# A change to a kernel

A Trainium2 kernel in Tile. Each change is traced through the code before it is run; then its result is given, and at the end why.

## The inputs

From the reference program:

~~~python
D_MODEL = 2048
BATCH = 1
SEQ = 256
DEPTH = 2
GRID_W = 64
CTX_LEN = 256
N_MIXERS = 2
N_HEADS = 16
HEAD_DIM = D_MODEL // N_HEADS
WIN_H = 8
WIN_W = 16
CHUNK = 128
N_GROUPS = 16
GROUP_DIM = D_MODEL // N_GROUPS
D_FF = -(-(8 * D_MODEL) // (3 * 256)) * 256
N_NA = (DEPTH + 1) // 2
N_GM = DEPTH // 2
ALPHA = (2 * DEPTH) ** 0.25
BETA = (8 * DEPTH) ** -0.25
LN_EPS = 1e-5
kernel_name = "hybrid_natten_gmlp_deepnorm_dit"
_drawn_inputs = setup_inputs
def setup_inputs(seed: int = 0) -> dict:
    key = jax.random.key(seed)
    ks = jax.random.split(key, 19)
    nrm = jax.random.normal
    f32 = jnp.float32
    D = D_MODEL
    return {
        "x": nrm(ks[0], (BATCH, SEQ, D), f32),
        "c": nrm(ks[1], (BATCH, D), f32),
        "ctx": nrm(ks[2], (BATCH, CTX_LEN, D), f32),
        "c_ctx": nrm(ks[3], (D,), f32),
        "ada_w": nrm(ks[4], (DEPTH, D, 6 * D), f32) * D ** -0.5,
        "ada_b": nrm(ks[5], (DEPTH, 6 * D), f32) * 0.01,
        "ln_g": 1.0 + 0.02 * nrm(ks[6], (DEPTH, 2, D), f32),
        "ln_b": 0.02 * nrm(ks[7], (DEPTH, 2, D), f32),
        "na_w_qkv": nrm(ks[8], (N_NA, D, 3 * D), f32) * D ** -0.5,
        "na_w_o": nrm(ks[9], (N_NA, D, D), f32) * (D ** -0.5 * BETA),
        "na_rpb": 0.1 * nrm(ks[10], (N_NA, N_HEADS, 2 * WIN_H - 1, 2 * WIN_W - 1), f32),
        "gm_w_in": nrm(ks[11], (N_GM, D, 2 * D), f32) * D ** -0.5,
        "gm_ln_g": 1.0 + 0.02 * nrm(ks[12], (N_GM, D), f32),
        "gm_ln_b": 0.02 * nrm(ks[13], (N_GM, D), f32),
        "gm_w_s": nrm(ks[14], (N_GM, N_GROUPS, CHUNK, CHUNK), f32) * CHUNK ** -0.5,
        "gm_b_s": 0.02 * nrm(ks[15], (N_GM, N_GROUPS, CHUNK), f32),
        "gm_w_out": nrm(ks[16], (N_GM, D, D), f32) * (D ** -0.5 * BETA),
        "ffn_w_in": nrm(ks[17], (DEPTH, D, 2 * D_FF), f32) * D ** -0.5,
        "ffn_w_out": nrm(ks[18], (DEPTH, D_FF, D), f32) * (D_FF ** -0.5 * BETA),
    }
def setup_inputs(seed=0):
    import zlib
    import numpy as np
    out = dict(_drawn_inputs(seed))
    spreads = {}
    factors = {'ada_b': 6.031, 'na_rpb': 8.0, 'gm_ln_g': 8.0, 'gm_ln_b': 8.0, 'gm_b_s': 8.0}
    for name, (base, spread) in spreads.items():
        noise = np.random.default_rng([zlib.crc32(name.encode()), seed]).standard_normal(out[name].shape)
        drawn = base * np.exp(spread * noise) if base else spread * noise
        out[name] = __import__('jax').numpy.asarray(drawn.astype(out[name].dtype))
    for name, factor in factors.items():
        out[name] = (out[name] * factor).astype(out[name].dtype)
    return out
~~~

## The kernel

This version passes the check below.

~~~python
from contextlib import ExitStack
from functools import partial
import numpy as np
import concourse.bass as bass
import concourse.tile as tile
from concourse import mybir
from concourse.bass_isa import ReduceOp
from concourse._compat import with_exitstack
F32 = mybir.dt.float32
F32R = mybir.dt.float32r
BF16 = mybir.dt.bfloat16
AF = mybir.ActivationFunctionType
ALU = mybir.AluOpType
AX = mybir.AxisListType
PSUM = bass.MemoryType.PSUM
P = 128
D = 2048
NT = 256
KT = D // P
NB = D // 512
DFF = 5632
FT = DFF // P
FB = DFF // 512
NH = 16
GW = 64
ROWS = NT // GW
WIN_H = 8
WIN_W = 16
ALPHA = 4 ** 0.25
EPS = 1e-5
SCALE = P ** -0.5
MASKED = -1e30
SH1, SC1, G1, SH2, SC2, G2 = range(6)
SUM_AT = {(0, G1): 2.5}
HK0 = 3
RAW = 4
ADA = 6
FETCH = 5
SCRATCH = 4096
BUSY = 0.3
DVE0 = 4
W0 = HK0 * P + 512
EARLY = tuple((3 + 4 * g + h, h, 4 * g) for g in range(3) for h in range(4))
EN = 4
EARLY_END = {HK0 + h: 12 for h in range(4)}
@with_exitstack
def hybrid_kernel(ctx: ExitStack, tc: tile.TileContext, i, out):
    nc = tc.nc
    V, S, T = nc.vector, nc.scalar, nc.tensor
    outer = ctx.enter_context(tc.tile_pool(name="outer", bufs=1))
    c_col = outer.tile([P, KT, 2], F32, tag="ccol", name="c_col")
    tc.keep_in_program_order(nc.sync.dma_start(c_col, i["c_col"]))
    badj = outer.tile([P, 2, 6, KT], F32, tag="badj", name="badj")
    ident = outer.tile([P, P], F32, tag="ident", name="ident")
    eps_t = outer.tile([P, 1], F32, tag="eps", name="eps_t")
    nc.gpsimd.memset(eps_t, EPS)
    warm = outer.tile([P, 1], F32, tag="warm", name="warm")
    tc.keep_in_program_order(S.activation(warm, eps_t, AF.Silu))
    lncol = outer.tile([P, 4, 2, KT], F32, tag="lncol", name="lncol")
    cols = outer.tile([P, 2, 6, KT], F32, tag="cols", name="cols")
    cols2 = outer.tile([P, 2, 6, KT], F32, tag="cols2", name="cols2")
    gate = {}
    def load(src, name):
        r = outer.tile([P, 1024], F32, tag="ada", name=name, bufs=ADA)
        tc.keep_in_program_order(nc.scalar.dma_start(r, src))
        return r
    def spread(dst, src):
        nc.sync.dma_start(dst[0:1, :], src[None, :])
        nc.gpsimd.partition_broadcast(dst, dst[0:1, :])
    def pin(ins):
        return tc.keep_in_program_order(ins)
    def mm3(ps, sh, sl, mh, ml, first, last, keep=lambda ins: ins):
        keep(T.matmul(ps, sh, mh, start=first, stop=False))
        keep(T.matmul(ps, sh, ml, start=False, stop=False))
        keep(T.matmul(ps, sl, mh, start=False, stop=last))
    def split_into(hi, lo, src):
        S.copy(hi, src)
        V.tensor_tensor(lo, src, hi.bitcast(F32), ALU.subtract)
    queue, ready = [], []
    pos = {"n": 0, "bufs": 2, "wide": None, "pin": True}
    def enqueue(src, name, widths=(1024, 1024), extra=False):
        off = 0
        for n, w in enumerate(widths):
            queue.append((src[:, off : off + w], f"{name}_{off}", w, n if extra else None))
            off += w
    def prefetch(k):
        while len(ready) < k and queue:
            src, name, n, at = queue.pop(0)
            raw = outer.tile([P, 1024], F32, tag="raw", name=f"r{name}", bufs=RAW)
            (pin if pos["pin"] else lambda ins: ins)(nc.sync.dma_start(raw[:, :n], src))
            if at is not None:
                hi, lo = pos["extra"][:, 2 * at, :], pos["extra"][:, 2 * at + 1, :]
                split_into(hi, lo, raw)
                ready.append((hi, lo))
                continue
            m = pos["n"]
            pos["n"] += 1
            if pos["wide"] is not None and m % 5 > 2:
                pool, tag, bufs = pos["wide"], "B", 2
            else:
                pool, tag, bufs = outer, "A", 3
            hi = pool.tile([P, 1024], F32R, tag="hi" + tag, name=f"h{name}", bufs=bufs)
            lo = pool.tile([P, 1024], F32R, tag="lo" + tag, name=f"l{name}", bufs=bufs)
            split_into(hi[:, :n], lo[:, :n], raw[:, :n])
            ready.append((hi, lo))
    def piece():
        prefetch(1)
        got = ready.pop(0)
        prefetch(pos["bufs"] - 1)
        return got
    def take(k):
        prefetch(k)
        got = ready[:k]
        del ready[:k]
        return got
    loaded = {}
    def dot_task(layer, t, nt, half):
        key = (layer, t, nt, half)
        def fetch():
            src = i["ada_t"][dot_index(layer, t, nt)]
            loaded[key] = load(src[:, half * 1024 : (half + 1) * 1024], f"ad{layer}{t}{nt}{half}")
        def run():
            r = loaded.pop(key)
            o = (cols2 if half else cols)[:, layer, t, :]
            pin(V.scalar_tensor_tensor(
                r, r, 1.0, c_bc[:, half * 1024 : (half + 1) * 1024], ALU.mult, ALU.mult,
                accum_out=o[:, nt : nt + 1],
            ))
            if nt == KT - 1 and half:
                o = cols[:, layer, t, :]
                V.tensor_tensor(o, o, cols2[:, layer, t, :], ALU.add)
                V.tensor_tensor(o, o, badj[:, layer, t, :], ALU.add)
        return [(layer, t), 0.5, run, fetch]
    def gate_task(layer, t, kt, half):
        key = (layer, t, kt, half)
        sl = slice(half * 1024, (half + 1) * 1024)
        def fetch():
            if kt == 0 and half == 0:
                g = outer.tile([P, D], F32, tag="gate", name=f"gate{layer}{t}")
                gate[(layer, t)] = g
                nc.gpsimd.memset(g, 0.0)
                nc.gpsimd.dma_start(g[0:1, :], i["ada_b_row"][layer, t : t + 1, :])
            loaded[key] = load(i["ada_g"][gate_index(layer, t, kt)][:, sl], f"ag{layer}{t}{kt}{half}")
        def run():
            g = gate[(layer, t)][:, sl]
            pin(V.scalar_tensor_tensor(g, loaded.pop(key), c_col[:, kt, 0:1], g, ALU.mult, ALU.add))
        return [(layer, t), 0.5, run, fetch]
    def act_split(src, name, at=None):
        if at is not None:
            split_into(at[0], at[1], src)
            return at
        gh = outer.tile([P, NT], F32R, tag="gh", name=f"gh{name}", bufs=4)
        gl = outer.tile([P, NT], F32R, tag="gl", name=f"gl{name}", bufs=4)
        split_into(gh, gl, src)
        return gh, gl
    def sum_task(layer, t):
        def run():
            g = gate[(layer, t)]
            nc.gpsimd.partition_all_reduce(g, g, P, ReduceOp.add)
        return [(layer, t), SUM_AT.get((layer, t), 0.5), run, None]
    tasks, side = [], []
    state = {"credit": 0.0, "rate": 0.0}
    def fetch_ahead():
        for t in tasks[:FETCH]:
            if t[3]:
                t[3]()
                t[3] = None
    def add_tasks(layer, *ts):
        for t in ts:
            if t in (G1, G2):
                tasks.extend(gate_task(layer, t, k, e) for k in range(KT) for e in range(2))
                tasks.append(sum_task(layer, t))
            else:
                tasks.extend(dot_task(layer, t, k, e) for k in range(KT) for e in range(2))
    def pop_task():
        fetch_ahead()
        tasks.pop(0)[2]()
        fetch_ahead()
    def tick(n=1.0):
        fetch_ahead()
        if side:
            side.pop(0)()
            n *= BUSY
        state["credit"] += n * state["rate"] if tasks else 0.0
        while tasks and state["credit"] >= tasks[0][1]:
            state["credit"] -= tasks[0][1]
            pop_task()
        if not tasks:
            state["credit"] = 0.0
    def need(*keys):
        while any(t[0] in keys for t in tasks):
            pop_task()
    def pace(units):
        state["rate"] = sum(t[1] for t in tasks) / units
    for kt in range(KT):
        enqueue(i["w_kv0"][kt], f"kv{kt}", (W0,))
        for at, h, k0 in EARLY:
            if at == kt:
                enqueue(i["w_k"][h][:, k0 * P : (k0 + EN) * P], f"we{h}_{k0}", (EN * P,))
    V_AT_Q = {3 + 4 * g: g + 1 for g in range(3)}
    for h in range(NH):
        if h in EARLY_END:
            enqueue(i["w_k"][h - HK0][:, EARLY_END[h] * P :], f"wk{h}", ((KT - EARLY_END[h]) * P,))
        elif h >= HK0:
            enqueue(i["w_k"][h - HK0], f"wk{h}")
        enqueue(i["w_q"][h], f"wq{h}")
        if h in V_AT_Q:
            for kg in range(4):
                enqueue(i["w_v"][V_AT_Q[h] - 1, kg], f"wv{h}_{kg}")
    def enqueue_out(w, kts, name):
        for nh in range(2):
            for k2 in range(kts // 2):
                enqueue(w[nh, k2], f"{name}{nh}_{k2}", extra=nh == 1 and k2 == kts // 2 - 1)
    def enqueue_ffn(layer):
        for part in range(2):
            for kg in range(4):
                enqueue(i["w_in_t"][layer, part, 0, kg], f"wt{layer}{part}{kg}", extra=part == 0 and kg == 2)
        for fb in range(1, FB):
            for part in range(2):
                for kg in range(4):
                    enqueue(i["w_in_t"][layer, part, fb, kg], f"wf{layer}{part}{fb}{kg}")
        enqueue_out(i["w_out"][layer], FT, f"wd{layer}")
    enqueue_out(i["w_o"], KT, "wo")
    enqueue_ffn(0)
    for nb in (4, 5, 6, 7, 0, 1, 2, 3):
        for kg in range(4):
            enqueue(i["w_gin"][nb, kg], f"wg{nb}{kg}", extra=nb == 4 and kg == 2)
    enqueue_out(i["w_gout"], KT, "wgo")
    enqueue_ffn(1)
    oT = outer.tile([P, NH, NT], F32, tag="xT", name="oT")
    with tc.tile_pool(name="attnX", bufs=1) as px, ExitStack() as late:
        ah = px.tile([P, KT, 512], F32R, tag="ah", name="ah")
        al = px.tile([P, KT, 512], F32R, tag="al", name="al")
        kh, kl, vt = {}, {}, {}
        early = {}
        def put_k(h, ps):
            if h in EARLY_END:
                V.tensor_tensor(early[h], ps, early[h], ALU.add)
                ps = early[h]
            kh[h] = pa.tile([P, 512], F32R, tag="kh", name=f"kh{h}", bufs=3)
            kl[h] = pa.tile([P, 512], F32R, tag="kl", name=f"kl{h}", bufs=3)
            split_into(kh[h], kl[h], ps)
        def put_v(g, tb, ps):
            if tb == 0:
                vt[g] = pa.tile([P, 4, 512], F32, tag="v", name=f"v{g}")
            S.copy(vt[g][:, tb, :], ps)
        stp = ExitStack()
        stp_pool = stp.enter_context(tc.tile_pool(name="stp", bufs=1, space=PSUM))
        with tc.tile_pool(name="st", bufs=1) as st:
            slots = [(st, "ada", 3)] * 3 + [(outer, "gate", 1)]
            def load_st(src, name, n):
                pool, tag, bufs = slots[n % 4]
                r = pool.tile([P, 2048], F32, tag=tag, name=name, bufs=bufs)
                pin(nc.sync.dma_start(r, src))
                return r
            held = {}
            def fetch(kt):
                for t in range(2):
                    src = i["ada_s"][kt - DVE0] if t and kt >= DVE0 else i["ada_p"][kt, t]
                    held[kt, t] = load_st(src, f"ap{kt}{t}", 2 * kt + t)
                load_x(kt)
            zero = st.tile([P, 512], F32, tag="zero", name="zero")
            nc.gpsimd.memset(zero, 0.0)
            c_pad = st.tile([P, KT, 32], F32, tag="cpad", name="c_pad")
            nc.gpsimd.memset(c_pad, 0.0)
            sel = st.tile([P, 2], F32, tag="sel", name="sel")
            pin(nc.scalar.dma_start(sel, i["sel"]))
            pin(nc.scalar.dma_start(badj[:, 0], i["ada_b_col"][:, 0]))
            pin(S.activation(c_pad[:, :, 0:2], c_col, AF.Silu))
            pin(S.activation(c_col, c_col, AF.Silu))
            mod = st.tile([P, 2, KT, 2], F32, tag="mod", name="mod")
            kps = [stp_pool.tile([P, 512], F32, tag=f"k{h}", name=f"kps{h}") for h in range(HK0)]
            vps = [stp_pool.tile([P, 512], F32, tag=f"v{b}", name=f"vps{b}") for b in range(4)]
            xt = {}
            c_bc = outer.tile([P, D], F32, tag="cbc", name="c_bc")
            cc_bc = oT[:, 0 : D // NT, :].rearrange("p a b -> p (a b)")
            dps = {}
            raw_c = st.tile([P, KT, 2], F32, tag="rawc", name="raw_c")
            def dot_dve(kt, t):
                r = held.pop((kt, t))
                junk = outer.tile([P, D], BF16, tag="ada", name=f"junk{kt}", bufs=ADA)
                for n, (o, bc) in enumerate(((junk, cc_bc), (r, c_bc))):
                    V.scalar_tensor_tensor(
                        o, r, 1.0, bc, ALU.mult, ALU.mult, accum_out=raw_c[:, kt, 1 - n : 2 - n]
                    )
                V.tensor_scalar(mod[:, 1, kt, :], raw_c[:, kt, :], badj[:, 0, SH1, kt : kt + 1], None, ALU.add)
            def dot(kt, t):
                if t and kt >= DVE0:
                    return dot_dve(kt, t)
                if t == 0:
                    dps[kt] = stp_pool.tile([P, 512], F32, tag="a", name=f"aps{kt}")
                r = held.pop((kt, t))
                for kk in range(KT):
                    g = 32 * (kk % 4)
                    pin(T.matmul(
                        dps[kt][g : g + 32, t * P : (t + 1) * P], c_pad[:, kk, :], r[:, kk * P : (kk + 1) * P],
                        start=kk < 4, stop=kk >= KT - 4, tile_position=(0, g),
                    ))
            def gather(kt):
                ps = dps.pop(kt)
                ts = 1 if kt >= DVE0 else 2
                row = st.tile([P, 2 * P], F32, tag="row", name=f"row{kt}", bufs=1)
                S.copy(row[:, 0 : ts * P], ps[:, 0 : ts * P])
                o = ps[:, 256:260].rearrange("p (t b) -> p t b", t=2)
                for t in range(ts):
                    pin(T.matmul(o[:, t, :], row[:, t * P : (t + 1) * P], sel, start=True, stop=True))
                for t, ada in enumerate((SC1, SH1)[:ts]):
                    V.tensor_scalar(mod[:, t, kt, :], o[:, t, :], badj[:, 0, ada, kt : kt + 1], None, ALU.add)
            def load_x(kt):
                xt[kt] = st.tile([P, 512], F32, tag="xt", name=f"xt{kt}", bufs=3)
                pin(nc.sync.dma_start(xt[kt], i["xcT"][kt]))
            def modulate(kt):
                tmp = st.tile([P, 512], F32, tag="tmp", name=f"tmp{kt}", bufs=2)
                for b in range(2):
                    sl = slice(b * 256, (b + 1) * 256)
                    S.activation(
                        tmp[:, sl], xt[kt][:, sl], AF.Identity,
                        bias=mod[:, 1, kt, b : b + 1], scale=mod[:, 0, kt, b : b + 1],
                    )
                split_into(ah[:, kt, :], al[:, kt, :], tmp)
            for n, bc in enumerate((c_bc, cc_bc)):
                pin(nc.scalar.dma_start(bc[0:1, :], i["c_rows"][n][None, :]))
                nc.gpsimd.partition_broadcast(bc, bc[0:1, :])
            for t in (SC1, SC2):
                V.tensor_scalar(badj[:, 0, t, :], badj[:, 0, t, :], 1.0, None, ALU.add)
            def heat(n, width):
                for _ in range(n):
                    pin(T.matmul(vps[3][:, :width], zero[:, :P], zero[:, :width], start=True, stop=True))
            heat(2, 512)
            heat(1, 256)
            fetch(0)
            prefetch(1)
            fetch(1)
            for t in range(2):
                dot(0, t)
                heat(1, 256 - 128 * t)
            gather(0)
            heat(3, 256)
            modulate(0)
            for kt in range(KT):
                hi, lo = piece()
                first, last = kt == 0, kt == KT - 1
                def keys(h):
                    c = slice(h * P, (h + 1) * P)
                    mm3(kps[h], hi[:, c], lo[:, c], ah[:, kt, :], al[:, kt, :], first, last, pin)
                def values(b):
                    c, tb = slice(HK0 * P, W0), slice(b * P, (b + 1) * P)
                    mm3(vps[b], ah[:, kt, tb], al[:, kt, tb], hi[:, c], lo[:, c], first, last, pin)
                def dots(k):
                    if k < KT:
                        if k > 2:
                            fetch(k)
                        for t in range(2):
                            dot(k, t)
                def rows(k):
                    if k < KT:
                        gather(k)
                ahead = kt + 2 if kt > 1 else kt + 1
                keys(0)
                if kt == 2:
                    rows(3)
                    modulate(3)
                keys(1)
                keys(2)
                dots(ahead)
                values(0)
                values(1)
                rows(ahead)
                values(2)
                values(3)
                if kt == 0:
                    modulate(1)
                    for bc in (c_bc, cc_bc):
                        pin(S.activation(bc, bc, AF.Silu))
                    fetch(2)
                if kt == 1:
                    modulate(2)
                    dots(3)
                    pos["bufs"], pos["pin"] = 3, False
                for at, h, k0 in EARLY:
                    if at == kt:
                        h += HK0
                        hi, lo = piece()
                        ps = stp_pool.tile([P, 512], F32, tag="a", name=f"eps{h}{k0}")
                        for j in range(EN):
                            c = slice(j * P, (j + 1) * P)
                            mm3(ps, hi[:, c], lo[:, c], ah[:, k0 + j, :], al[:, k0 + j, :], j == 0, j == EN - 1, pin)
                        if h in early:
                            V.tensor_tensor(early[h], ps, early[h], ALU.add)
                        else:
                            free = NH - 2 * (h - HK0 + 1)
                            early[h] = oT[:, free : free + 2, :].rearrange("p a b -> p (a b)")
                            V.tensor_copy(early[h], ps)
                if 2 < kt and kt + 1 < KT:
                    modulate(kt + 1)
            nc.sync.dma_start(lncol, i["ln_col"])
            nc.sync.dma_start(ident, i["ident"])
            nc.sync.dma_start(badj[:, 1], i["ada_b_col"][:, 1])
            for t in (SC1, SC2):
                V.tensor_scalar(badj[:, 1, t, :], badj[:, 1, t, :], 1.0, None, ALU.add)
        pa = late.enter_context(tc.tile_pool(name="attnA", bufs=1))
        for h in range(HK0):
            put_k(h, kps[h])
        for b in range(4):
            put_v(0, b, vps[b])
        stp.close()
        mp = ctx.enter_context(tc.tile_pool(name="mp", bufs=1, space=PSUM))
        def acc_tile(name):
            return mp.tile([P, 512], F32, tag="acc", name=name, bufs=4)
        def s_tile(name):
            return mp.tile([P, 512], F32, tag="s", name=name, bufs=2)
        def t_tile(name):
            return mp.tile([P, 512], F32, tag="t", name=name, bufs=2)
        add_tasks(0, SH2, SC2, G1)
        pace(126)
        pend = []
        with tc.tile_pool(name="attnB", bufs=1) as pb:
            qh, ql = {}, {}
            def advance():
                stage = pend.pop(0)
                if stage:
                    stage()
            def unit(n=1.0):
                tick(n)
                if pend:
                    advance()
            def proj_q(h):
                ps = acc_tile(f"qps{h}")
                for half in range(2):
                    hi, lo = piece()
                    for kk in range(8):
                        kt = half * 8 + kk
                        c = slice(kk * P, (kk + 1) * P)
                        mm3(ps[:, 0:NT], hi[:, c], lo[:, c], ah[:, kt, 0:NT], al[:, kt, 0:NT], kt == 0, kt == KT - 1)
                    if half == 0:
                        unit()
                qh[h] = pb.tile([P, NT], F32R, tag="qh", name=f"qh{h}", bufs=2)
                ql[h] = pb.tile([P, NT], F32R, tag="ql", name=f"ql{h}", bufs=2)
                S.activation(qh[h], ps[:, 0:NT], AF.Copy, scale=SCALE)
                V.scalar_tensor_tensor(
                    ql[h], ps[:, 0:NT], SCALE, qh[h].bitcast(F32), ALU.mult, ALU.subtract
                )
                unit()
                pend.extend(attention(h))
            def proj_k(h):
                ps = acc_tile(f"kps{h}")
                k0 = EARLY_END.get(h, 0)
                for k1 in range(k0, KT, 8):
                    hi, lo = piece()
                    for kt in range(k1, min(k1 + 8, KT)):
                        c = slice((kt - k1) * P, (kt - k1 + 1) * P)
                        mm3(ps, hi[:, c], lo[:, c], ah[:, kt, :], al[:, kt, :], kt == k0, kt == KT - 1)
                    unit(2.0)
                put_k(h, ps)
            def proj_v(g):
                ps = [acc_tile(f"vps{g}{b}") for b in range(4)]
                for k2 in range(8):
                    hi, lo = piece()
                    for kk in range(2):
                        kt = k2 * 2 + kk
                        c = slice(kk * 512, (kk + 1) * 512)
                        for b in range(4):
                            tb = slice(b * P, (b + 1) * P)
                            mm3(ps[b], ah[:, kt, tb], al[:, kt, tb], hi[:, c], lo[:, c], kt == 0, kt == KT - 1)
                    unit(2.0)
                for b in range(4):
                    put_v(g, b, ps[b])
            def attention(h):
                pr, pt = [], []
                def scores():
                    bias = pb.tile([P, 6 * GW], F32, tag="bias", name=f"bias{h}", bufs=2)
                    nc.sync.dma_start(bias, i["bias"][h])
                    for qb in range(2):
                        ps = s_tile(f"s{h}{qb}")
                        qs = slice(qb * P, (qb + 1) * P)
                        mm3(ps, qh[h][:, qs], ql[h][:, qs], kh[h], kl[h], True, True)
                        off = (1 - qb) * 2 * GW
                        V.tensor_tensor(ps[:, 0:NT], ps[:, 0:NT], bias[:, off : off + NT], ALU.add)
                        nm = pb.tile([P, 1], F32, tag="nm", name=f"nm{h}{qb}", bufs=4)
                        V.tensor_reduce(nm, ps, AX.X, ALU.max, negate=True)
                        sm = pb.tile([P, 1], F32, tag="sm", name=f"sm{h}{qb}", bufs=4)
                        p = pb.tile([P, 512], F32, tag="p", name=f"p{h}{qb}", bufs=2)
                        S.activation(p, ps, AF.Exp, bias=nm, accum_out=sm)
                        V.reciprocal(sm, sm)
                        S.activation(p, p, AF.Copy, scale=sm)
                        pr.append(p)
                def transpose():
                    for g2 in range(2):
                        ps = t_tile(f"pt{h}{g2}")
                        for j in range(2):
                            kb = g2 * 2 + j
                            for qb in range(2):
                                c0 = j * NT + qb * P
                                T.transpose(ps[:, c0 : c0 + P], pr[qb][:, kb * P : (kb + 1) * P], ident)
                        th = pb.tile([P, 512], F32R, tag="th", name=f"th{h}{g2}", bufs=2)
                        tl = pb.tile([P, 512], F32R, tag="tl", name=f"tl{h}{g2}", bufs=2)
                        split_into(th, tl, ps)
                        pt.append((th, tl))
                def values():
                    g, c = h // 4, (h % 4) * P
                    vh = pb.tile([P, 4, P], F32R, tag="vh", name=f"vh{h}")
                    vl = pb.tile([P, 4, P], F32R, tag="vl", name=f"vl{h}")
                    split_into(vh, vl, vt[g][:, :, c : c + P])
                    ps = t_tile(f"o{h}")
                    for kb in range(4):
                        th, tl = pt[kb // 2]
                        ks = slice((kb % 2) * NT, (kb % 2 + 1) * NT)
                        mm3(ps[:, 0:NT], vh[:, kb, :], vl[:, kb, :], th[:, ks], tl[:, ks], kb == 0, kb == 3)
                    S.copy(oT[:, h, :], ps[:, 0:NT])
                return [scores, None, transpose, values]
            for h in range(NH):
                if h >= HK0:
                    proj_k(h)
                proj_q(h)
                if h in V_AT_Q:
                    while len(pend) > 8:
                        advance()
                    proj_v(V_AT_Q[h])
            while pend:
                advance()
    need((0, SH2), (0, SC2))
    main = ctx.enter_context(tc.tile_pool(name="main", bufs=1))
    pos["wide"] = main
    pos["bufs"] = 5
    h_t = main.tile([P, 2, D], F32, tag="h", name="h_t")
    main.tile([P, 32], F32, tag="pad", name="pad_main")
    nc.sync.dma_start(h_t, i["x_tok"])
    def act_tiles(name):
        return (
            main.tile([P, KT, NT], F32R, tag="acth", name=name + "h"),
            main.tile([P, KT, NT], F32R, tag="actl", name=name + "l"),
        )
    def stats_tile(name):
        return main.tile([P, 2, NB, 6], F32, tag="st", name=f"st{name}", bufs=2)
    def residual(ps, b, nb, g, st, name):
        sl = slice(nb * 512, (nb + 1) * 512)
        tmp = main.tile([P, 512], F32, tag="tmp", name=f"y{name}{b}{nb}", bufs=2)
        V.tensor_tensor(tmp, ps, g[:, sl], ALU.mult)
        V.scalar_tensor_tensor(h_t[:, b, sl], h_t[:, b, sl], ALPHA, tmp, ALU.mult, ALU.add)
        V.bn_stats(st[:, b, nb, :], h_t[:, b, sl])
    def moments(b, st, name):
        mv = main.tile([P, 2], F32, tag="mv", name=f"mv{name}{b}", bufs=2)
        V.bn_aggr(mv, st[:, b].rearrange("p a s -> p (a s)"))
        rs = main.tile([P, 2], F32, tag="rs", name=f"rs{name}{b}", bufs=2)
        S.activation(rs[:, 0:1], mv[:, 1:2], AF.Sqrt, bias=eps_t)
        V.reciprocal(rs[:, 0:1], rs[:, 0:1])
        if name == "out":
            return mv, rs
        V.scalar_tensor_tensor(rs[:, 1:2], mv[:, 0:1], -1.0, rs[:, 0:1], ALU.mult, ALU.mult)
        return mv, rs
    def preload_sqrt(st):
        S.activation(warm, st[:, 0, 0, 0:1], AF.Sqrt)
    def normalise(t3, b, nb, rs):
        sl = slice(nb * 512, (nb + 1) * 512)
        V.tensor_scalar(t3[:, b, sl], t3[:, b, sl], rs[:, 0:1], rs[:, 1:2], ALU.mult, ALU.add)
    def affine_tasks(t3, src, name, rs=None):
        rows = {}
        def run(nb, b):
            def go():
                if b == 0:
                    rows[nb] = [main.tile([P, 512], F32, tag="zt", name=f"lr{name}{nb}{n}", bufs=2) for n in range(2)]
                    for n in range(2):
                        spread(rows[nb][n], src[n, nb * 512 : (nb + 1) * 512])
                sl = slice(nb * 512, (nb + 1) * 512)
                if rs:
                    normalise(t3, b, nb, rs[b])
                V.tensor_tensor(t3[:, b, sl], t3[:, b, sl], rows[nb][0], ALU.mult)
                V.tensor_tensor(t3[:, b, sl], t3[:, b, sl], rows[nb][1], ALU.add)
            return go
        side.extend(run(nb, b) for nb in range(NB) for b in range(2))
    class Modulated:
        def __init__(self, ln, layer, tsh, tsc, name):
            self.name = name
            self.ca = main.tile([P, KT], F32, tag="ca", name=f"ca{name}", bufs=2)
            self.cb = main.tile([P, KT], F32, tag="cb", name=f"cb{name}", bufs=2)
            V.tensor_tensor(self.ca, lncol[:, ln, 0, :], cols[:, layer, tsc, :], ALU.mult)
            V.tensor_tensor(self.cb, lncol[:, ln, 1, :], cols[:, layer, tsc, :], ALU.mult)
            V.tensor_tensor(self.cb, self.cb, cols[:, layer, tsh, :], ALU.add)
            self.xh = self.xl = None
            self.rs = {}
        def part(self, b, q):
            name, ca, cb = self.name, self.ca, self.cb
            tb = slice(b * P, (b + 1) * P)
            if q % 2:
                sl = slice(q * 512, (q + 1) * 512)
                S.activation(h_t[:, b, sl], h_t[:, b, sl], AF.Identity, bias=self.rs[b][:, 1:2], scale=self.rs[b][:, 0:1])
            else:
                normalise(h_t, b, q, self.rs[b])
            ps = t_tile(f"zt{name}{b}{q}")
            for j in range(4):
                kt = 4 * q + j
                T.transpose(ps[:, j * P : (j + 1) * P], h_t[:, b, kt * P : (kt + 1) * P], ident)
            tmp = main.tile([P, 4, P], F32, tag="zt", name=f"zs{name}{b}{q}", bufs=2)
            for j in range(4):
                kt = 4 * q + j
                src = ps[:, j * P : (j + 1) * P]
                if j or q % 2 == 0:
                    S.activation(tmp[:, j, :], src, AF.Identity, bias=cb[:, kt : kt + 1], scale=ca[:, kt : kt + 1])
                else:
                    V.tensor_scalar(tmp[:, j, :], src, ca[:, kt : kt + 1], cb[:, kt : kt + 1], ALU.mult, ALU.add)
            ks = slice(4 * q, 4 * q + 4)
            split_into(self.xh[:, ks, tb], self.xl[:, ks, tb], tmp)
        def first(self, b, st):
            if b == 0:
                self.xh, self.xl = act_tiles(self.name)
            self.rs[b] = moments(b, st, self.name)[1]
            for q in range(2):
                self.part(b, q)
        def rest(self):
            for b in range(2):
                for q in range(2, 4):
                    self.part(b, q)
    START = 4
    HOLD = 4
    LAST = 7
    QUIET = 2
    AHEAD = 400
    def project_out(kts, src, key, name, finish, extra, last=False):
        st = stats_tile(name)
        hold = LAST if last else HOLD
        for nh in range(2):
            if nh == 0:
                ps = [[acc_tile(f"po{name}{nh}{n}{b}") for b in range(2)] for n in range(2)]
            else:
                ps = [[s_tile(f"po{name}{nh}0{b}") for b in range(2)]]
                ps.append([acc_tile(f"po{name}{nh}1{b}") for b in range(2)])
            def products(kt, x, w, n, b):
                c, tb = slice(n * 512, (n + 1) * 512), slice(b * P, (b + 1) * P)
                mm3(ps[n][b], x[0][:, tb], x[1][:, tb], w[0][:, c], w[1][:, c], kt == 0, kt == kts - 1)
            def fetch(kt, n):
                xs = []
                for k in range(n):
                    at = None
                    if k >= START:
                        if k % 2 == 0:
                            e = outer.tile([P, 4, NT], F32R, tag="ada", name=f"e{name}{k}", bufs=ADA)
                        at = e[:, 2 * (k % 2), :], e[:, 2 * (k % 2) + 1, :]
                    xs.append(act_split(src(kt + k), f"{name}{nh}_{kt + k}", at))
                return xs, take(n)
            k0 = 0
            if nh == 1:
                xs, ws = fetch(0, START)
                for n in range(2):
                    for j in range(START):
                        for b in range(2):
                            products(j, xs[j], ws[j], n, b)
                preload_sqrt(st)
                k0 = START
            k1 = kts - hold if nh == 1 else kts
            for kt in range(k0, k1):
                if nh == 1 and kt == max(k1 - 9, k0):
                    pos["extra"] = extra()
                w = piece() if nh == 0 or kt < k1 - START else take(1)[0]
                x = act_split(src(kt), f"{name}{nh}_{kt}")
                for n in range(2):
                    for b in range(2):
                        products(kt, x, w, n, b)
                if nh == 0 or kt < k1 - QUIET:
                    tick()
            if nh == 0:
                need(key)
                g = gate[key]
                for n in range(2):
                    for b in range(2):
                        residual(ps[n][b], b, n, g, st, name)
            else:
                xs, ws = fetch(k1, hold)
                for b in range(2):
                    for n in range(2):
                        for j in range(hold):
                            products(k1 + j, xs[j], ws[j], n, b)
                        with tc.high_priority(AHEAD):
                            residual(ps[n][b], b, 2 + n, g, st, name)
                    if not last:
                        with tc.high_priority(AHEAD):
                            finish(b, st)
                if last:
                    for b in range(2):
                        finish(b, st)
    def block_T(m, ps, held, turn=()):
        xh, xl = m.xh, m.xl
        turn = list(turn)
        def products(k2, w, b):
            for kk in range(2):
                kt = k2 * 2 + kk
                c, tb = slice(kk * 512, (kk + 1) * 512), slice(b * P, (b + 1) * P)
                mm3(ps[b], xh[:, kt, tb], xl[:, kt, tb], w[0][:, c], w[1][:, c], kt == 0, kt == KT - 1)
        if held:
            ws = take(HOLD)
            for b in range(2):
                for k2 in range(HOLD):
                    products(k2, ws[k2], b)
            m.rest()
        for k2 in range(HOLD if held else 0, 8):
            w = piece()
            for b in range(2):
                products(k2, w, b)
            tick()
            if turn and k2 >= 2:
                turn.pop(0)()
    def ffn(layer, m, key, name, finish, free, last=False):
        pg = [acc_tile(f"pg{layer}{b}") for b in range(2)]
        block_T(m, pg, True)
        free.close()
        with tc.tile_pool(name=f"ffn{layer}", bufs=1) as pf:
            g0 = outer.tile([P, KT, NT], F32, tag="xT", name=f"gTa{layer}")
            g1 = pf.tile([P, FT - KT, NT], F32, tag="gTb", name=f"gTb{layer}")
            def gT(f, n=1):
                return g0[:, f : f + n, :] if f < KT else g1[:, f - KT : f - KT + n, :]
            def flip(fb, sg, f2):
                ps = t_tile(f"gt{layer}{fb}{f2}")
                for j in range(2):
                    c = (f2 * 2 + j) * P
                    for b in range(2):
                        T.transpose(ps[:, j * NT + b * P : j * NT + (b + 1) * P], sg[b][:, c : c + P], ident)
                S.copy(gT(4 * fb + 2 * f2, 2), ps)
            turn = []
            for fb in range(FB):
                if fb:
                    pg = [acc_tile(f"pg{layer}{fb}{b}") for b in range(2)]
                    block_T(m, pg, False, turn)
                sg = [pf.tile([P, 512], F32, tag="sg", name=f"sg{layer}{fb}{b}", bufs=3) for b in range(2)]
                for b in range(2):
                    S.activation(sg[b], pg[b], AF.Silu)
                pu = [acc_tile(f"pu{layer}{fb}{b}") for b in range(2)]
                block_T(m, pu, False)
                for b in range(2):
                    V.tensor_tensor(sg[b], pu[b], sg[b], ALU.mult)
                turn = [partial(flip, fb, sg, f2) for f2 in range(2)]
            side[:0] = turn
            if last:
                last_rows()
            def extra():
                return outer.tile([P, 4, 1024], F32R, tag="xT", name=f"extra{layer}")
            project_out(FT, lambda f: gT(f)[:, 0, :], key, name, finish, extra, last)
    m = Modulated(0, 0, SH2, SC2, "f0")
    free = ExitStack()
    pw = free.enter_context(tc.tile_pool(name="pw", bufs=1))
    pw.tile([P, 32], F32, tag="pad", name="pad_pw")
    project_out(
        KT, lambda k: oT[:, k, :], (0, G1), "wo", m.first,
        lambda: pw.tile([P, 4, 1024], F32R, tag="w", name="extra_o"),
    )
    affine_tasks(h_t, i["ln_row"][0], "a0")
    add_tasks(0, G2)
    add_tasks(1, SH1, SC1, SH2, SC2)
    pace(235)
    m2 = []
    def begin(b, st):
        if b == 0:
            need((1, SH1), (1, SC1), (1, SH2), (1, SC2))
            m2.append(Modulated(1, 1, SH1, SC1, "m1"))
        m2[0].first(b, st)
    ffn(0, m, (0, G2), "d0", begin, free)
    m = m2[0]
    affine_tasks(h_t, i["ln_row"][1], "a1")
    add_tasks(1, G1)
    pace(62)
    free = ExitStack()
    pg = free.enter_context(tc.tile_pool(name="gm", bufs=1))
    ws = pg.tile([P, NH, P], F32, tag="ws", name="ws")
    nc.sync.dma_start(ws, i["w_s"])
    bs = pg.tile([P, NH], F32, tag="bs", name="bs")
    nc.sync.dma_start(bs, i["b_s"])
    pg.tile([P, 16], F32, tag="pad", name="pad_gm")
    vv = pg.tile([P, 2, D], F32, tag="vv", name="vv")
    st = stats_tile("v")
    for nb in range(NB):
        ps = [acc_tile(f"gv{nb}{b}") for b in range(2)]
        block_T(m, ps, nb == 0)
        for b in range(2):
            sl = slice(nb * 512, (nb + 1) * 512)
            S.activation(vv[:, b, sl], ps[b], AF.Gelu)
            V.bn_stats(st[:, b, nb, :], vv[:, b, sl])
    uT = outer.tile([P, KT, NT], F32, tag="xT", name="uT")
    us = {}
    def spatial(nb, g2):
        u = us[nb]
        tp = t_tile(f"uvt{nb}{g2}")
        sp = s_tile(f"sp{nb}{g2}")
        for j in range(2):
            g = nb * 4 + g2 * 2 + j
            c = slice((g2 * 2 + j) * P, (g2 * 2 + j + 1) * P)
            o = sp[:, j * NT : (j + 1) * NT].rearrange("p (b c) -> p b c", b=2)
            T.matmul(o, ws[:, g, :], vv[:, :, g * P : (g + 1) * P], start=True, stop=True)
            V.scalar_tensor_tensor(u[:, :, c], o, bs[:, g : g + 1], u[:, :, c], ALU.add, ALU.mult)
        for j in range(2):
            c = slice((g2 * 2 + j) * P, (g2 * 2 + j + 1) * P)
            for b in range(2):
                T.transpose(tp[:, j * NT + b * P : j * NT + (b + 1) * P], u[:, b, c], ident)
        S.copy(uT[:, nb * 4 + g2 * 2 : nb * 4 + g2 * 2 + 2, :], tp)
    for nb in range(NB):
        ps = [acc_tile(f"gu{nb}{b}") for b in range(2)]
        if nb == 0:
            rs = [moments(b, st, "v")[1] for b in range(2)]
            affine_tasks(vv, i["gm_row"], "av", rs)
        block_T(m, ps, False)
        us[nb] = pg.tile([P, 2, 512], F32, tag="u", name=f"u{nb}", bufs=2)
        for b in range(2):
            S.activation(us[nb][:, b, :], ps[b], AF.Gelu)
        if nb:
            for g2 in range(2):
                spatial(nb - 1, g2)
    side.extend((lambda: spatial(NB - 1, 0), lambda: spatial(NB - 1, 1)))
    m = Modulated(2, 1, SH2, SC2, "f1")
    project_out(
        KT, lambda k: uT[:, k, :], (1, G1), "go", m.first,
        lambda: pg.tile([P, 4, 1024], F32R, tag="vv", name="extra_g"),
    )
    affine_tasks(h_t, i["ln_row"][2], "a2")
    add_tasks(1, G2)
    pace(160)
    lr = []
    def last_rows():
        r = main.tile([P, 2, D], F32, tag="acth", name="last_rows")
        for n in range(2):
            spread(r[:, n, :], i["ln_row"][3, n])
        lr.extend((r[:, 0, :], r[:, 1, :]))
    def store(b, st):
        mv, rs = moments(b, st, "out")
        for nb in range(NB):
            sl = slice(nb * 512, (nb + 1) * 512)
            z = h_t[:, b, sl]
            V.scalar_tensor_tensor(z, z, mv[:, 0:1], lr[0][:, sl], ALU.subtract, ALU.mult)
            V.scalar_tensor_tensor(z, z, rs[:, 0:1], lr[1][:, sl], ALU.mult, ALU.add)
            nc.sync.dma_start(out[b * P : (b + 1) * P, sl], z)
    ffn(1, m, (1, G2), "d1", store, free, True)
def dot_keys():
    keys = []
    for layer, ts in ((0, (SH2, SC2)), (1, (SH1, SC1, SH2, SC2))):
        keys += [(layer, t, nt) for t in ts for nt in range(KT)]
    return keys
DOT = {k: n for n, k in enumerate(dot_keys())}
def dot_index(layer, t, nt):
    return DOT[(layer, t, nt)]
def gate_index(layer, t, kt):
    return (layer * 2 + (t == G2)) * KT + kt
def blocks_512(w):
    k, n = w.shape
    return w.reshape(k // 512, 4, P, n // 512, 512).transpose(3, 0, 2, 1, 4).reshape(n // 512, k // 512, P, 2048)
def halves(w):
    k = w.shape[0]
    return w.reshape(k // 256, 2, P, 2, 1024).transpose(3, 0, 2, 1, 4).reshape(2, k // 256, P, 2048)
def heads(w):
    return w.reshape(KT, P, -1, P).transpose(2, 1, 0, 3).reshape(-1, P, 2048)
def bias_layout(rpb):
    r2, c, kr, kc = np.ix_(np.arange(2), np.arange(GW), np.arange(6), np.arange(GW))
    row_rel = kr + 5 - r2
    lo = np.clip(c - WIN_W // 2, 0, GW - WIN_W)
    inside = (kc >= lo) & (kc < lo + WIN_W)
    col_rel = np.where(inside, kc - c + WIN_W - 1, 0)
    shape = (2, GW, 6, GW)
    row_rel, col_rel, inside = (np.broadcast_to(a, shape) for a in (row_rel, col_rel, inside))
    b = np.where(inside[None], rpb[:, row_rel, col_rel], np.float32(MASKED))
    return b.reshape(NH, P, 6 * GW)
def lay_out(x, c, ctx, c_ctx, ada_w, ada_b, ln_g, ln_b, na_w_qkv, na_w_o, na_rpb,
            gm_w_in, gm_ln_g, gm_ln_b, gm_w_s, gm_b_s, gm_w_out, ffn_w_in, ffn_w_out):
    a = {}
    x, ctx = x[0], ctx[0]
    rows = np.stack([c[0], c_ctx])
    a["c_rows"] = rows
    a["c_col"] = rows.reshape(2, KT, P).transpose(2, 1, 0)
    xc = np.concatenate([x, ctx], 0)
    a["xcT"] = xc.T.reshape(KT, P, 512)
    a["x_tok"] = x.reshape(2, P, D).transpose(1, 0, 2)
    a["ada_b_col"] = ada_b.reshape(2, 6, KT, P).transpose(3, 0, 1, 2)
    a["ada_b_row"] = ada_b.reshape(2, 6, D)
    g4, b4 = ln_g.reshape(4, D), ln_b.reshape(4, D)
    a["ln_row"] = np.stack([g4, b4], 1)
    a["ln_col"] = a["ln_row"].reshape(4, 2, KT, P).transpose(3, 0, 1, 2)
    aw = ada_w.reshape(2, D, 6, D)
    dot = np.empty((len(DOT), P, D), np.float32)
    for (layer, t, nt), n in DOT.items():
        dot[n] = aw[layer, :, t, nt * P : (nt + 1) * P].T
    a["ada_t"] = dot
    a["ada_g"] = np.concatenate(
        [aw[layer, :, t, :].reshape(KT, P, D) for layer in range(2) for t in (G1, G2)], 0
    )
    a["ada_p"] = np.stack(
        [[aw[0, :, t, kt * P : (kt + 1) * P].reshape(KT, P, P).transpose(1, 0, 2).reshape(P, 2048)
          for t in (SC1, SH1)] for kt in range(KT)]
    )
    a["ada_s"] = np.stack([aw[0, :, SH1, kt * P : (kt + 1) * P].T for kt in range(DVE0, KT)])
    wq, wk, wv = (na_w_qkv[0][:, n * D : (n + 1) * D] for n in range(3))
    w0 = np.concatenate([wk[:, : HK0 * P], wv[:, :512]], 1)
    a["w_kv0"] = w0.reshape(KT, P, W0)
    a["ident"] = np.eye(P, dtype=np.float32)
    a["sel"] = np.tile(np.eye(32, 2, dtype=np.float32), (4, 1))
    a["w_q"] = heads(wq)
    a["w_k"] = heads(wk)[HK0:]
    a["w_v"] = blocks_512(wv)[1:]
    a["bias"] = bias_layout(na_rpb[0])
    a["w_o"] = halves(na_w_o[0])
    parts = ffn_w_in.reshape(2, D, 2, DFF)
    a["w_in_t"] = np.stack([[blocks_512(parts[n, :, p]) for p in range(2)] for n in range(2)])
    a["w_out"] = np.stack([halves(w) for w in ffn_w_out])
    a["w_gin"] = blocks_512(gm_w_in[0])
    a["w_gout"] = halves(gm_w_out[0])
    a["gm_row"] = np.stack([gm_ln_g[0], gm_ln_b[0]])
    a["w_s"] = gm_w_s[0].transpose(2, 0, 1)
    a["b_s"] = gm_b_s[0].T
    return {k: np.ascontiguousarray(v) for k, v in a.items()}
def kernel(**inputs):
    import concourse.bacc as bacc
    from concourse.bass_utils import run_bass_kernel_spmd
    arrays = lay_out(**{k: np.asarray(v) for k, v in inputs.items()})
    nc = bacc.Bacc("TRN2", target_bir_lowering=False, num_devices=1, dynamic_dma_scratch_size=SCRATCH)
    aps = {
        k: nc.dram_tensor(f"in_{k}", v.shape, mybir.dt.from_np(v.dtype), kind="ExternalInput").ap()
        for k, v in arrays.items()
    }
    out = nc.dram_tensor("out", (NT, D), F32, kind="ExternalOutput").ap()
    with tile.TileContext(nc) as tc:
        hybrid_kernel(tc, aps, out)
    r = run_bass_kernel_spmd(nc, [{f"in_{k}": v for k, v in arrays.items()}], core_ids=[0])
    return r.results[0]["out"].reshape(1, NT, D)
~~~

## The check

Each version is built for the chip and then run in the instruction-level simulator with its race detector on. The run must end, and the outputs must be finite and agree with the reference within bounds. A version can fail by a data race, a semaphore race, a deadlock, NaN or inf, wrong values, a read of memory that it has not written, or a refusal by the build. The simulator fills memory that was never written with NaN and refuses most reads of bytes that still belong to an earlier tile. Tile gives a tile its slot at its first write; tiles of one tag take their slots in the order in which the code first writes them, while other ready work may be reordered; a deadlock over slots is found when the kernel is built.

## Change 1, to the kernel above

~~~diff
--- before.py
+++ after.py
@@ -4,7 +4,6 @@
 import concourse.bass as bass
 import concourse.tile as tile
 from concourse import mybir
-from concourse.bass_isa import ReduceOp
 from concourse._compat import with_exitstack
 F32 = mybir.dt.float32
 F32R = mybir.dt.float32r
@@ -31,7 +30,7 @@
 SCALE = P ** -0.5
 MASKED = -1e30
 SH1, SC1, G1, SH2, SC2, G2 = range(6)
-SUM_AT = {(0, G1): 2.5}
+ROW_AFTER = 2.0
 HK0 = 3
 RAW = 4
 ADA = 6
@@ -59,6 +58,7 @@
     lncol = outer.tile([P, 4, 2, KT], F32, tag="lncol", name="lncol")
     cols = outer.tile([P, 2, 6, KT], F32, tag="cols", name="cols")
     cols2 = outer.tile([P, 2, 6, KT], F32, tag="cols2", name="cols2")
+    dram = ctx.enter_context(tc.tile_pool(name="dram", bufs=1, space=bass.MemoryType.DRAM))
     gate = {}
     def load(src, name):
         r = outer.tile([P, 1024], F32, tag="ada", name=name, bufs=ADA)
@@ -131,20 +131,6 @@
                 V.tensor_tensor(o, o, cols2[:, layer, t, :], ALU.add)
                 V.tensor_tensor(o, o, badj[:, layer, t, :], ALU.add)
         return [(layer, t), 0.5, run, fetch]
-    def gate_task(layer, t, kt, half):
-        key = (layer, t, kt, half)
-        sl = slice(half * 1024, (half + 1) * 1024)
-        def fetch():
-            if kt == 0 and half == 0:
-                g = outer.tile([P, D], F32, tag="gate", name=f"gate{layer}{t}")
-                gate[(layer, t)] = g
-                nc.gpsimd.memset(g, 0.0)
-                nc.gpsimd.dma_start(g[0:1, :], i["ada_b_row"][layer, t : t + 1, :])
-            loaded[key] = load(i["ada_g"][gate_index(layer, t, kt)][:, sl], f"ag{layer}{t}{kt}{half}")
-        def run():
-            g = gate[(layer, t)][:, sl]
-            pin(V.scalar_tensor_tensor(g, loaded.pop(key), c_col[:, kt, 0:1], g, ALU.mult, ALU.add))
-        return [(layer, t), 0.5, run, fetch]
     def act_split(src, name, at=None):
         if at is not None:
             split_into(at[0], at[1], src)
@@ -153,11 +139,21 @@
         gl = outer.tile([P, NT], F32R, tag="gl", name=f"gl{name}", bufs=4)
         split_into(gh, gl, src)
         return gh, gl
-    def sum_task(layer, t):
+    def row_task(layer, t):
         def run():
-            g = gate[(layer, t)]
-            nc.gpsimd.partition_all_reduce(g, g, P, ReduceOp.add)
-        return [(layer, t), SUM_AT.get((layer, t), 0.5), run, None]
+            ps = t_tile(f"gr{layer}{t}")
+            T.transpose(ps[:KT, :P], cols[:, layer, t, :], ident)
+            row = outer.tile([KT, P], F32, tag="grow", name=f"grow{layer}{t}")
+            S.copy(row, ps[:KT, :P])
+            d = dram.tile([KT, P], F32, tag="grow", name=f"gd{layer}{t}", bufs=4)
+            nc.gpsimd.dma_start(d, row)
+            g = outer.tile([P, D], F32, tag="gate", name=f"gate{layer}{t}")
+            flat = d.rearrange("a b -> (a b)")
+            for nb in range(NB):
+                sl = slice(nb * 512, (nb + 1) * 512)
+                nc.gpsimd.dma_start(g[:, sl], flat[sl].partition_broadcast(P))
+            gate[(layer, t)] = g
+        return [(layer, t), ROW_AFTER, run, None]
     tasks, side = [], []
     state = {"credit": 0.0, "rate": 0.0}
     def fetch_ahead():
@@ -165,13 +161,11 @@
             if t[3]:
                 t[3]()
                 t[3] = None
-    def add_tasks(layer, *ts):
+    def add_dots(layer, *ts):
         for t in ts:
-            if t in (G1, G2):
-                tasks.extend(gate_task(layer, t, k, e) for k in range(KT) for e in range(2))
-                tasks.append(sum_task(layer, t))
-            else:
-                tasks.extend(dot_task(layer, t, k, e) for k in range(KT) for e in range(2))
+            tasks.extend(dot_task(layer, t, k, e) for k in range(KT) for e in range(2))
+    def add_row(layer, t):
+        tasks.append(row_task(layer, t))
     def pop_task():
         fetch_ahead()
         tasks.pop(0)[2]()
@@ -411,7 +405,9 @@
             return mp.tile([P, 512], F32, tag="s", name=name, bufs=2)
         def t_tile(name):
             return mp.tile([P, 512], F32, tag="t", name=name, bufs=2)
-        add_tasks(0, SH2, SC2, G1)
+        add_dots(0, G1)
+        add_row(0, G1)
+        add_dots(0, SH2, SC2)
         pace(126)
         pend = []
         with tc.tile_pool(name="attnB", bufs=1) as pb:
@@ -742,19 +738,21 @@
         lambda: pw.tile([P, 4, 1024], F32R, tag="w", name="extra_o"),
     )
     affine_tasks(h_t, i["ln_row"][0], "a0")
-    add_tasks(0, G2)
-    add_tasks(1, SH1, SC1, SH2, SC2)
+    add_dots(0, G2)
+    add_row(0, G2)
+    add_dots(1, SH1, SC1, G1, SC2)
     pace(235)
     m2 = []
     def begin(b, st):
         if b == 0:
-            need((1, SH1), (1, SC1), (1, SH2), (1, SC2))
+            need((1, SH1), (1, SC1), (1, G1), (1, SC2))
             m2.append(Modulated(1, 1, SH1, SC1, "m1"))
         m2[0].first(b, st)
     ffn(0, m, (0, G2), "d0", begin, free)
     m = m2[0]
     affine_tasks(h_t, i["ln_row"][1], "a1")
-    add_tasks(1, G1)
+    add_row(1, G1)
+    add_dots(1, SH2)
     pace(62)
     free = ExitStack()
     pg = free.enter_context(tc.tile_pool(name="gm", bufs=1))
@@ -802,13 +800,16 @@
             for g2 in range(2):
                 spatial(nb - 1, g2)
     side.extend((lambda: spatial(NB - 1, 0), lambda: spatial(NB - 1, 1)))
-    m = Modulated(2, 1, SH2, SC2, "f1")
-    project_out(
-        KT, lambda k: uT[:, k, :], (1, G1), "go", m.first,
-        lambda: pg.tile([P, 4, 1024], F32R, tag="vv", name="extra_g"),
-    )
+    m3 = []
+    def ready_f1():
+        need((1, SH2))
+        m3.append(Modulated(2, 1, SH2, SC2, "f1"))
+        return pg.tile([P, 4, 1024], F32R, tag="vv", name="extra_g")
+    project_out(KT, lambda k: uT[:, k, :], (1, G1), "go", lambda b, st: m3[0].first(b, st), ready_f1)
+    m = m3[0]
     affine_tasks(h_t, i["ln_row"][2], "a2")
-    add_tasks(1, G2)
+    add_dots(1, G2)
+    add_row(1, G2)
     pace(160)
     lr = []
     def last_rows():
@@ -827,14 +828,12 @@
     ffn(1, m, (1, G2), "d1", store, free, True)
 def dot_keys():
     keys = []
-    for layer, ts in ((0, (SH2, SC2)), (1, (SH1, SC1, SH2, SC2))):
+    for layer, ts in ((0, (SH2, SC2, G1, G2)), (1, (SH1, SC1, G1, SH2, SC2, G2))):
         keys += [(layer, t, nt) for t in ts for nt in range(KT)]
     return keys
 DOT = {k: n for n, k in enumerate(dot_keys())}
 def dot_index(layer, t, nt):
     return DOT[(layer, t, nt)]
-def gate_index(layer, t, kt):
-    return (layer * 2 + (t == G2)) * KT + kt
 def blocks_512(w):
     k, n = w.shape
     return w.reshape(k // 512, 4, P, n // 512, 512).transpose(3, 0, 2, 1, 4).reshape(n // 512, k // 512, P, 2048)
@@ -864,7 +863,6 @@
     a["xcT"] = xc.T.reshape(KT, P, 512)
     a["x_tok"] = x.reshape(2, P, D).transpose(1, 0, 2)
     a["ada_b_col"] = ada_b.reshape(2, 6, KT, P).transpose(3, 0, 1, 2)
-    a["ada_b_row"] = ada_b.reshape(2, 6, D)
     g4, b4 = ln_g.reshape(4, D), ln_b.reshape(4, D)
     a["ln_row"] = np.stack([g4, b4], 1)
     a["ln_col"] = a["ln_row"].reshape(4, 2, KT, P).transpose(3, 0, 1, 2)
@@ -873,9 +871,6 @@
     for (layer, t, nt), n in DOT.items():
         dot[n] = aw[layer, :, t, nt * P : (nt + 1) * P].T
     a["ada_t"] = dot
-    a["ada_g"] = np.concatenate(
-        [aw[layer, :, t, :].reshape(KT, P, D) for layer in range(2) for t in (G1, G2)], 0
-    )
     a["ada_p"] = np.stack(
         [[aw[0, :, t, kt * P : (kt + 1) * P].reshape(KT, P, P).transpose(1, 0, 2).reshape(P, 2048)
           for t in (SC1, SH1)] for kt in range(KT)]
~~~

### Trace

**Step 1. The hunks in order.**
- The `ReduceOp` import and `SUM_AT` go. `ROW_AFTER = 2.0` comes.
- A DRAM pool `dram` is opened.
- `gate_task` and `sum_task` go.
- `row_task` comes. It uses PSUM tag `t`, new SBUF tag `grow` ([16,128]), DRAM tag `grow` (4 buffers), SBUF tag `gate` and the gpsimd DMA queue.
- `add_tasks` becomes `add_dots` plus `add_row`.
- The attention phase now queues G1 dots, the G1 row, then SH2 and SC2.
- FFN 0 queues G2 dots, its row, then layer 1 SH1, SC1, G1, SC2. `begin` needs these four.
- After FFN 0 the queue gets row (1,G1) and dots (1,SH2).
- `Modulated(2,...)` moves into `ready_f1`, the `extra` callback.
- FFN 1 queues G2 dots and their row.
- `dot_keys` grows. `ada_g`, `ada_b_row` and `gate_index` go.

**Step 2. Is the gate the same number?** `dot[n] = aw[layer, :, t, nt*P:(nt+1)*P].T` puts output feature nt·128+p on partition p. The dot multiplies by `c_bc`, which was passed through Silu in the prologue at `kt == 0`, before any task. Half 0 goes to `cols`, half 1 to `cols2`. At nt=15, half 1, both are added, then `badj[:, layer, t, :]`. For t=2 and t=5 `badj` holds the plain bias, because the 1.0 is added only for SC1 and SC2. `ada_b_col` loads all six vectors for both layers. The old form added the same bias row once, so the values agree.

**Step 3. Indices.** `dot_keys` gives 4·16 + 6·16 = 160 blocks, and `lay_out` fills each through `DOT`. Every `add_dots` pair is present: (0; G1, SH2, SC2, G2) and (1; SH1, SC1, G1, SC2, SH2, G2). No remaining code names `ada_g` or `ada_b_row`.

**Step 4. The transpose.** `T.transpose(ps[:KT, :P], cols[:, layer, t, :], ident)` has a [128,16] stationary operand and a 128×128 identity, giving [16,128] in fp32. Row nt, column p is feature nt·128+p. The output is 512 bytes in one bank. `ident` is loaded at the end of the `st` block and tasks are first added after that. ScalarE reads PSUM and writes `row` in SBUF, which is legal.

**Step 5. Can the PSUM tag `t` deadlock?** Two buffers exist. `row_task` runs only inside `tick`, `need` or `pop_task`. `flip`, `transpose`, attention `values`, `part` and `spatial` each take a `t` tile and finish with it without calling `tick`. The `need(key)` in `project_out` holds four `acc` tiles but no `t`. No half-filled tile waits behind the new one, so the rotation is safe.

**Step 6. The DRAM round trip.** `nc.gpsimd.dma_start(d, row)` writes [16,128]. `flat = d.rearrange("a b -> (a b)")` has 2048 contiguous elements. For nb=0, 1 and 3 the slices are 0:512, 512:1024 and 1536:2048, each broadcast over 128 partitions into `g[:, sl]`. A source may repeat, while destination elements are each named once. Is same-queue order relied on? The Trainium skill's DMA page says one queue does not order a read after a write. Here `d` is a tile from a pool, so Tile tracks the dependency and emits the completion wait. Four gates make four `d` tiles. Each broadcast is 128 runs of 2 KiB, about eight data descriptors per engine, which is small.

**Step 7. The `gate` slot, one buffer.** Its prologue users are the loads with n%4 = 3, read by `dot` or `dot_dve` before attention. Gate (0,G1) is written in attention and read by `residual` in "wo", both nh halves. Gate (0,G2) is queued after that `project_out` returns and read in "d0". Row (1,G1) is queued after `ffn(0...)` returns, although its dots run earlier. They write only `cols`. Gate (1,G2) is queued after "go". Every new first write therefore follows the last read of the previous gate in code. Had row (1,G1) been queued beside its dots, `begin` could have met the slot while "d0" still read it. `add_row(1, G1)` placed after the call closes this.

**Step 8. Is each gate present at `need(key)`?** The row task carries the same key as its dots, and tasks are popped from the front. For (0,G1), `need((0, SH2), (0, SC2))` already empties everything before it. (0,G2) and (1,G2) rows are popped at the latest by `need(key)` after nh=0. (1,G1) has its row first in the queue, and its dots were forced by `begin`. `gate[key]` exists each time.

**Step 9. The `ada` tag, six buffers.** `fetch_ahead` looks at five tasks, a row task having no fetch, so at most five loads are unconsumed. The `e` tiles are taken only for k ≥ 4, with hold 7 in the last `project_out`, where `need((1, G2))` has left the queue empty. In "go" hold is 4, so no `e` tile competes with the SH2 loads.

**Step 10. `ready_f1`.** KT=16 and hold=4 give k1=12, k0=4, and max(3,4)=4. The callback runs once, at kt=4 of nh=1, before `finish`. It forces (1,SH2), and (1,SC2) was forced in `begin`, so `Modulated` reads finished columns. Its `ca` and `cb` take the slots of "f0", which is finished. The lambda's `m3[0]` exists before `m.first`. The last `vv` readers, spatial(3,·), were popped in nh=0 ticks. Their outputs feed kt 12 to 15, as that loop needs.

**Step 11. Space, in bytes per partition.** Outer is 110016 plus 512 = 110528. Attention adds 65536 + 20480 + 23808, total 220352. The prologue is 110528 + 65536 + 40352 = 216416. FFN is 110528 + 74624 + 34816 = 219968. The gMLP phase is 110528 + 74624 + 32896 = 218048. With 224 KiB less the 4096-byte scratch the limit is about 225,100, so about 4,750 bytes remain at the tightest point.

**Step 12. Engines.** Neighbours in the queues are tracked by Tile. None of the new transpose, copy or DMA instructions is pinned. Removing `partition_all_reduce` takes no hand-written wait with it. `flat[sl].partition_broadcast(P)` is a method on an access pattern that the other lines do not use. Its definition is left out, so a small build risk stays.

**Step 13. Weighing.** No fault was found. The riskiest new access is the broadcast read of `d` after its write on the same queue. It is closed by `d = dram.tile(...)`, whose dependencies Tile tracks. The second risk is the single `gate` buffer, closed by the position of each `add_row`. The forecast is a pass.

Verdict before the run: it passes the check (chance of passing: 85 in 100).

### Result

The version passed the check. It also gave the right result on a Trainium2 chip.

## Why change 1 passed

A near version read memory that it had not written, or went out of bounds:

~~~text
RuntimeError: Attempt to read data for sbuf tensor cols_67 (id: 12) accessed memory that's partially uninitialized
~~~

From that version to this one:

~~~diff
--- before.py
+++ after.py
@@ -746,5 +746,5 @@
     def begin(b, st):
         if b == 0:
-            need((1, SH1), (1, SC1), (1, SH2), (1, SC2))
+            need((1, SH1), (1, SC1), (1, G1), (1, SC2))
             m2.append(Modulated(1, 1, SH1, SC1, "m1"))
         m2[0].first(b, st)
@@ -801,9 +801,11 @@
                 spatial(nb - 1, g2)
     side.extend((lambda: spatial(NB - 1, 0), lambda: spatial(NB - 1, 1)))
-    m = Modulated(2, 1, SH2, SC2, "f1")
-    project_out(
-        KT, lambda k: uT[:, k, :], (1, G1), "go", m.first,
-        lambda: pg.tile([P, 4, 1024], F32R, tag="vv", name="extra_g"),
-    )
+    m3 = []
+    def ready_f1():
+        need((1, SH2))
+        m3.append(Modulated(2, 1, SH2, SC2, "f1"))
+        return pg.tile([P, 4, 1024], F32R, tag="vv", name="extra_g")
+    project_out(KT, lambda k: uT[:, k, :], (1, G1), "go", lambda b, st: m3[0].first(b, st), ready_f1)
+    m = m3[0]
     affine_tasks(h_t, i["ln_row"][2], "a2")
     add_dots(1, G2)
~~~

The easiest break is the shift of layer 1's SH2. `add_dots(1, SH2)` now queues its 32 dots only after FFN 0, behind the (1,G1) row. `Modulated(2, 1, SH2, SC2, "f1")` reads all of `cols[:, layer, tsh, :]` in its constructor.

`pace(62)` spreads 2 + 16 = 18 credits over 62 units. The gMLP blocks give 4 + 7·8 = 60 ticks, and 16 affine entries cut theirs to 0.3, so about 48.8 units and 14.2 credits have accrued. Roughly 24 of the 32 dots have then run.

The near version built `Modulated` at that point. The only drain of SH2 there was in `begin`, before those dots were queued. The message names `cols` as partially uninitialized; it does not name the reading instruction, which is likely this constructor's add.

In this version `ready_f1` calls `need((1, SH2))` first, then builds `Modulated`. `project_out` calls it at kt=4 of the second half, before `finish`. `begin` has already drained SC2.

The deciding rule comes from the code: a column vector may be read only after its own dots were popped, and `need` sees only tasks already queued. The message confirms it.

The trace in hindsight. The forecast was right. Step 10 decided it: it runs the callback at kt=4, once, and finds (1,SH2) forced before `Modulated` reads its columns. Step 8 settles the row order and step 7 the single `gate` buffer. Step 13 ranks the DRAM read-back and `gate` as the main risks and leaves out the SH2 read, though step 10 had closed it. Recounted: 160 blocks and 220352 bytes in attention both hold. One clause is false: step 7 says that the (1,G1) dots write only `cols`, while the half-1 dots write their sums to `cols2`, as step 2 says; neither touches the `gate` slot, so its conclusion stands. Step 12 rested on the unprinted definition of `partition_broadcast` on an access pattern; the pass settles that it builds, and the chip's right result supports the DRAM round trip.

To carry over. When a change defers queued work past a drain call, check that every reader of its result, constructors included, comes after a drain issued once that work is in the queue.
